# A change to a kernel

A Trainium2 kernel in raw Bass. Each change is traced through the code before it is run; then its result is given, and at the end why.

## The inputs

From the reference program:

~~~python
D_MODEL = 1024
BATCH = 1
SEQ = 2048
DEPTH = 1
DEC_BATCH = 8
DEC_SEQ = 8
PAST_LEN = 4096
PAGE_SIZE = 128
HEAD_DIM = 64
H_A = 4
H_B = 6
H_C = 6
D_A = H_A * HEAD_DIM
D_B = H_B * HEAD_DIM
D_C = H_C * HEAD_DIM
D_MIX = D_A + D_B + D_C
D_FF = 4 * D_MODEL
DILATIONS = ((128, 1), (512, 4), (2048, 16))
MAX_WINDOW = 2048
BLK = 128
MLSTM_CHUNK = 128
RMS_EPS = 1e-6
SB_BIAS_INIT = -8.0
PROJ_SIZES = (D_A, D_A, D_A, D_A, H_A, H_A, D_B, D_B, D_B, D_C, D_C, D_C)
PROJ_COLS = sum(PROJ_SIZES)
kernel_name = 'hymba_mlstm_dilated_stickbreaking_step'
_drawn_inputs = setup_inputs
def setup_inputs(seed: int = 0) -> dict:
    key = jax.random.key(seed)
    ks = jax.random.split(key, 24)
    nrm = jax.random.normal
    n_pages = PAST_LEN // PAGE_SIZE
    n_phys = (DEC_BATCH * n_pages * 5) // 4
    wb = min(MAX_WINDOW, PAST_LEN)
    page_table = jax.random.permutation(ks[9], n_phys)[:DEC_BATCH * n_pages]
    page_table = page_table.reshape(DEC_BATCH, n_pages).astype(jnp.int32)
    return {
        'x_prompt': nrm(ks[0], (BATCH, SEQ, D_MODEL), jnp.float32),
        'x_sample': nrm(ks[1], (DEC_BATCH, DEC_SEQ, D_MODEL), jnp.float32),
        'state_mlstm_c': 0.1 * nrm(ks[2], (DEPTH, DEC_BATCH, H_A, HEAD_DIM, HEAD_DIM), jnp.float32),
        'state_mlstm_n': 0.5 * nrm(ks[3], (DEPTH, DEC_BATCH, H_A, HEAD_DIM), jnp.float32),
        'state_mlstm_m': 0.5 * nrm(ks[4], (DEPTH, DEC_BATCH, H_A), jnp.float32),
        'cache_win_k': nrm(ks[5], (DEPTH, DEC_BATCH, wb, H_B, HEAD_DIM), jnp.float32),
        'cache_win_v': nrm(ks[6], (DEPTH, DEC_BATCH, wb, H_B, HEAD_DIM), jnp.float32),
        'cache_sb_k': nrm(ks[7], (DEPTH, n_phys, PAGE_SIZE, H_C, HEAD_DIM), jnp.float32),
        'cache_sb_v': nrm(ks[8], (DEPTH, n_phys, PAGE_SIZE, H_C, HEAD_DIM), jnp.float32),
        'page_table': page_table,
        'w_in': nrm(ks[10], (DEPTH, D_MODEL, PROJ_COLS), jnp.float32) * D_MODEL ** -0.5,
        'b_igate': 0.1 * nrm(ks[11], (DEPTH, H_A), jnp.float32),
        'b_fgate': 3.0 + 0.1 * nrm(ks[12], (DEPTH, H_A), jnp.float32),
        'b_sb': SB_BIAS_INIT + 0.1 * nrm(ks[21], (DEPTH, H_C), jnp.float32),
        'g_mlstm': 1.0 + 0.05 * nrm(ks[13], (DEPTH, D_A), jnp.float32),
        'w_out': nrm(ks[14], (DEPTH, D_MIX, D_MODEL), jnp.float32) * D_MIX ** -0.5,
        'g_pre_mix': 1.0 + 0.05 * nrm(ks[15], (DEPTH, D_MODEL), jnp.float32),
        'g_post_mix': 1.0 + 0.05 * nrm(ks[16], (DEPTH, D_MODEL), jnp.float32),
        'g_pre_mlp': 1.0 + 0.05 * nrm(ks[17], (DEPTH, D_MODEL), jnp.float32),
        'g_post_mlp': 1.0 + 0.05 * nrm(ks[18], (DEPTH, D_MODEL), jnp.float32),
        'w_up': nrm(ks[19], (DEPTH, D_MODEL, D_FF), jnp.float32) * D_MODEL ** -0.5,
        'w_down': nrm(ks[20], (DEPTH, D_FF, D_MODEL), jnp.float32) * D_FF ** -0.5,
    }
def setup_inputs(seed=0):
    import zlib
    import numpy as np
    out = dict(_drawn_inputs(seed))
    spreads = {}
    factors = {'b_sb': 8.0}
    for name, (base, spread) in spreads.items():
        noise = np.random.default_rng([zlib.crc32(name.encode()), seed]).standard_normal(out[name].shape)
        drawn = base * np.exp(spread * noise) if base else spread * noise
        out[name] = __import__('jax').numpy.asarray(drawn.astype(out[name].dtype))
    for name, factor in factors.items():
        out[name] = (out[name] * factor).astype(out[name].dtype)
    return out
~~~

## The kernel

This version passes the check below. Parts that the changes do not touch are left out, as marked.

~~~python
from contextlib import ExitStack
import concourse.bass as bass
from concourse import mybir
F32 = mybir.dt.float32
F32R = mybir.dt.float32r
I32 = mybir.dt.int32
ALU = mybir.AluOpType
ACT = mybir.ActivationFunctionType
AX = mybir.AxisListType
P = 128
D = 1024
KD = D // P
HD = 64
HA, HB, HC = 4, 6, 6
NA, NB, NC = HA * HD, HB * HD, HC * HD
SEQ = 2048
NT = SEQ // P
DB, DT = 8, 8
NS = DB * DT
# ... lines 20 to 23 left out
PAGES, PAGE = 32, 128
# ... lines 25 to 36 left out
GA, GC, GB = 0, 4, 10
GROUPS = 16
class Mem:
    def __init__(self, nc, ctx, phase, kept=False):
# ... lines 41 to 46 left out
    def sb(self, name, shape, dt=F32):
        return self.ctx.enter_context(self.nc.sbuf_tensor(f"{self.phase}_{name}", shape, dt))
    def at(self, name, shape, place, dt=F32):
        n = 4
        for x in shape[1:]:
            n *= x
        tile = self.nc.alloc_sbuf_tensor_at(f"{self.phase}_{name}", shape, dt, offset=place[0])
        place[0] += -(-n // 32) * 32
        assert place[0] <= place[1]
        return tile
    def ps(self, name, shape):
        return self.ctx.enter_context(self.nc.psum_tensor(f"{self.phase}_{name}", shape, F32))
    def sem(self, name):
        self.sems.append(self.nc.alloc_semaphore(f"{self.phase}_{name}"))
        return self.sems[-1]
# ... lines 62 to 72 left out
def project_phase(nc, A, S, O, F):
    TILES = NT + 1
    WIDE = 3 * NC
    with ExitStack() as ctx:
# ... lines 77 to 85 left out
        ident = m.sb("ident", [P, P])
        X = [m.sb(f"X{i}", [P, D]) for i in range(2)]
        early = [nc.sbuf_base - 8 * D, nc.sbuf_base]
# ... lines 89 to 96 left out
        ms = m.sb("ms", [P, TILES])
# ... lines 98 to 102 left out
        E1, NCH, RX = HD + 1, NT, 3
# ... lines 104 to 181 left out
        y_out = [m.sem(f"y_out{i}") for i in range(2)]
# ... lines 183 to 189 left out
        consts = m.sem("consts")
# ... lines 191 to 309 left out
        def _(sp):
# ... lines 311 to 394 left out
            def result(c):
                sp.wait_ge(yc_ok, c + 1)
                sp.dma_start(S["yT"][0:2, :, c * P:(c + 1) * P].rearrange("g p t -> p g t"), YT[c % 2][:, :, :]).then_inc(y_out[c % 2], 16)
# ... lines 398 to 403 left out
            for v in range(3 * TILES):
# ... lines 405 to 427 left out
                if p == 2 and t == 4:
                    sp.dma_start(O["p_m"][0:1, :], mr[0:1, NCH, :]).then_inc(o_out, 16)
                if p == 2 and t in (5, 7, 9, 11):
                    F.load(sp, S, (t - 5) // 2)
# ... lines 432 to 444 stand in the diff
            for s in range(2):
# ... lines 446 to 541 left out
        def _(dve):
# ... lines 543 to 553 left out
            def low(t):
                dve.wait_ge(hi_ok, t + 1)
                for h in range(2):
                    if t == NT:
                        x = HH[t % 3][:, 4 * h:4 * h + 4, NS:P]
                        ins = dve.tensor_tensor(x, HP[:, h, :].rearrange("p (k t) -> p k t", k=4)[:, :, NS:P], x.bitcast(F32), ALU.subtract)
                        continue
                    ins = dve.tensor_tensor(HL[t % 3][:, 4 * h:4 * h + 4, :], HP[:, h, :].rearrange("p (k t) -> p k t", k=4),
                                            HH[t % 3][:, 4 * h:4 * h + 4, :].bitcast(F32), ALU.subtract)
                ins.then_inc(lo_ok, 1)
                if t == 0:
                    for k in range(2, KD):
                        first_low(k)
                dve.wait_ge(ms_ok, t + 1)
                dve.reciprocal(rs[:, t:t + 1], ms[:, t:t + 1]).then_inc(rs_ok, 1)
# ... lines 569 to 668 left out
            def turned_out(c):
                dve.wait_ge(yt_ok, c + 1)
                if c >= 2:
                    dve.wait_ge(y_out[c % 2], 16 * (c // 2))
                for g in range(2):
                    ins = dve.tensor_copy(YT[c % 2][:, g, :], pY[g][:, 0, :])
                ins.then_inc(yc_ok, 1)
# ... lines 676 to 717 left out
            for t in range(TILES):
# ... lines 719 to 732 left out
                    state(t)
# ... lines 734 to 742 stand in the diff
            def turn_tile(t):
# ... lines 744 to 874 left out
class FirstPair:
    CH = 512
# ... lines 877 to 879 left out
        self.first = self.last - 8 * SEQ - 32
        place = [self.first, self.last]
        self.Q, self.K, self.bsb = m.at("Q", [P, SEQ], place), m.at("K", [P, SEQ], place), m.at("bsb", [P, HC], place)
        self.first_in = [m.sem(f"first_in{i}") for i in range(4)]
# ... lines 884 to 888 left out
def stick_prompt_phase(nc, A, S, O, F):
    CH, QT_ = 512, 4
# ... lines 891 to 893 left out
    LEAD, TURN, NZ, NR, NW, NT_ = 2, 5, 4, 6, 3, 4
# ... lines 895 to 913 left out
        Q = [F.Q, m.sb("Q1", [P, SEQ])]
        K = [F.K, m.sb("K1", [P, SEQ])]
        V = [m.sb(f"V{i}", [P, SEQ // P, P]) for i in range(2)]
        PR = [m.sb(f"PR{i}", [P, QT_, 2, CH + 1]) for i in range(2)]
        W = [m.sb(f"W{i}", [P, QT_, 2, CH]) for i in range(NW)]
        T = [m.sb(f"T{i}", [P, CH]) for i in range(NT_)]
        m.sb("apart", [P, (F.last - nc.sbuf_base + 3) // 4])
        G = [m.sb(f"G{i}", [P, CH]) for i in range(NR)]
        R = [m.sb(f"R{i}", [P, CH + 1]) for i in range(NR)]
        YS = [m.sb(f"YS{i}", [P, CH]) for i in range(2)]
        ident = m.sb("ident", [P, P])
# ... lines 925 to 928 left out
        ZP = [m.ps(f"ZP{i}", [P, CH]) for i in range(NZ)]
# ... lines 930 to 932 left out
        consts = m.sem("consts")
        b_in, first_in = F.b_in, F.first_in
# ... lines 935 to 947 left out
        y_ok = m.sem("y_ok")
        y_out = [m.sem(f"y_out{i}") for i in range(2)]
# ... lines 950 to 1126 left out
def dilated_prompt_phase(nc, A, S, O, T):
# ... lines 1128 to 1176 left out
    with ExitStack() as ctx:
        m = Mem(nc, ctx, "pb")
        Q = [m.sb(f"Q{i}", [P, SEQ]) for i in range(3)]
        K = [m.sb(f"K{i}", [P, SEQ]) for i in range(3)]
# ... lines 1181 to 1190 left out
        FN = m.sb("FN", [P, SEQ])
        RD = m.sb("RD", [P, SEQ])
        mask = m.sb("mask", [P, 2 * P])
        assert nc.sbuf_base <= T.first
        AC = [m.ps(f"AC{i}", [P, 512]) for i in range(4)]
        ST = m.ps("ST", [P, 2, 512])
# ... lines 1197 to 1202 stand in the diff
        r_in = [m.sem(f"r_in{i}") for i in range(2)]
# ... lines 1204 to 1206 left out
        first_in = [m.sem(f"first_in{i}") for i in range(4)]
# ... lines 1208 to 1217 left out
        fn_ok = m.sem("fn_ok")
        ln_ok = m.sem("ln_ok")
        rd_ok = m.sem("rd_ok")
        y_ok = m.sem("y_ok")
        y_out = T.y_out
        block = ctx.enter_context(nc.Block())
        def found(a):
            return ST if a < LEAD and a % 2 else SA
        def upto(h, j):
            return CY * h + j + 1
        def kept(h):
            return slice(h % 2 * HD, (h % 2 + 1) * HD)
# ... lines 1230 to 1232 left out
        def _(sp):
            def load_qk(h):
                g, d, i = h // 2, slice(h % 2 * HD, (h % 2 + 1) * HD), h % 3
                if h >= 3:
                    sp.wait_ge(st_ok, upto(h - 3, CY - 1))
                if h == 0:
# ... lines 1239 to 1245 stand in the diff
                    for a in range(2):
                        sp.dma_start(dst[a * HD:(a + 1) * HD, :], src[d, 0:SEQ]).then_inc(qk_in[i], 16)
# ... lines 1248 to 1268 left out
            def spread(h):
# ... lines 1270 to 1273 left out
                if h >= 2:
# ... lines 1275 to 1281 stand in the diff
            load_v(0)
            for h in range(HB):
# ... lines 1284 to 1301 left out
        def _(pool):
# ... lines 1303 to 1313 left out
            def select(j):
# ... lines 1315 to 1317 left out
                ins = pool.affine_select(out=x[:, :, 0:P], in_=x[:, :, 0:P], compare_op=ALU.is_ge, fill=0.0, base=0,
                                         pattern=[[0, 2], [1, P]], channel_multiplier=-1)
                n = sum(width(b, u) == 2 * P for u in us)
                if n:
                    ins = pool.affine_select(out=x[:, 0:n, P:], in_=x[:, 0:n, P:], compare_op=ALU.is_ge, fill=0.0, base=0,
                                             pattern=[[0, n], [-1, P]], channel_multiplier=1)
                ins.then_inc(sel_ok, 1)
            def output(h, k, selected):
                c = slice(k * 512, (k + 1) * 512)
                pool.wait_ge(rd_ok, 4 * h + k + 1)
                pool.wait_ge(sel_ok, selected)
                pool.tensor_tensor(RD[kept(h), c], FN[kept(h), c], RD[kept(h), c], ALU.mult).then_inc(y_ok, 1)
                pool.wait_ge(y_ok, 4 * h + k + 1)
            for j in range(TOTAL):
# ... lines 1332 to 1341 stand in the diff
                x = EX[j % NE]
# ... lines 1343 to 1390 left out
        def _(dve):
# ... lines 1392 to 1450 left out
                    total(done // CY, (done % CY - 17) // 2)
# ... lines 1452 to 1457 stand in the diff
                return slice(i * HALF, (i + 1) * HALF)
            def natural(a):
                h, (b, us) = a // CY, ahead(a)
# ... lines 1461 to 1506 left out
class SampleState:
# ... lines 1508 to 1510 left out
        place = [nc.sbuf_usable_end // 32 * 32 - 19 * 1024, nc.sbuf_usable_end // 32 * 32]
        self.first = place[0]
# ... lines 1513 to 1515 left out
        self.C0 = m.at("C0", [HD + 1, DB, HA, HD], place)
# ... lines 1517 to 1520 left out
        self.ident = m.at("ident", [P, P], place)
# ... lines 1522 to 1527 left out
        self.y_out = m.sem("y_out")
# ... lines 1529 to 1542 left out
    def build(self, pool):
# ... lines 1544 to 1554 left out
        pool.affine_select(out=self.ident[:, :], in_=self.ident[:, :], compare_op=ALU.not_equal, fill=1.0, base=0,
                           pattern=[[-1, P]], channel_multiplier=1)
        pool.affine_select(out=self.bcol[:, :, :], in_=self.bcol[:, :, :], compare_op=ALU.is_ge, fill=0.0, base=0,
                           pattern=[[-DT, DB], [1, NS]], channel_multiplier=0).then_inc(self.built, 1)
        pool.wait_ge(self.built, 2)
        pool.affine_select(out=self.bcol[:, :, :], in_=self.bcol[:, :, :], compare_op=ALU.is_ge, fill=0.0, base=DT - 1,
                           pattern=[[DT, DB], [-1, NS]], channel_multiplier=0).then_inc(self.built, 1)
        pool.wait_ge(self.built, 3)
        pool.affine_select(out=self.tri[:, :], in_=self.tri[:, :], compare_op=ALU.is_ge, fill=0.0, base=0,
                           pattern=[[1, NS]], channel_multiplier=-1)
        pool.affine_select(out=self.mask[:, :], in_=self.mask[:, :], compare_op=ALU.is_ge, fill=NEG, base=0,
                           pattern=[[-1, NS]], channel_multiplier=1)
        pool.affine_select(out=self.blk[:, :], in_=self.blk[:, :], compare_op=ALU.is_ge, fill=0.0, base=0,
                           pattern=[[-DT, DB]], channel_multiplier=1)
        pool.affine_select(out=self.blast[:, :], in_=self.blast[:, :], compare_op=ALU.is_equal, fill=0.0, base=-(DT - 1),
                           pattern=[[-DT, DB]], channel_multiplier=1).then_inc(self.built, 1)
        pool.wait_ge(self.built, 4)
        pool.affine_select(out=tri, in_=tri, compare_op=ALU.is_ge, fill=0.0, base=0,
                           pattern=[[-DT, n], [0, DT]], channel_multiplier=1)
        pool.affine_select(out=mask, in_=mask, compare_op=ALU.is_ge, fill=NEG, base=DT - 1,
                           pattern=[[DT, n], [0, DT]], channel_multiplier=-1)
        pool.affine_select(out=last, in_=last, compare_op=ALU.is_equal, fill=0.0, base=-(DT - 1),
                           pattern=[[-DT, n], [0, DT]], channel_multiplier=1)
        pool.affine_select(out=self.blk[:, :], in_=self.blk[:, :], compare_op=ALU.is_ge, fill=0.0, base=DT - 1,
                           pattern=[[DT, DB]], channel_multiplier=-1).then_inc(self.built, 1)
# ... lines 1580 to 1583 left out
class CachedWindow:
    NK, TL, HW, STORES = 3, 10, 32, 16 * 5
    def __init__(self, nc, ctx):
        m = Mem(nc, ctx, "cw")
        self.K = [m.sb(f"K{i}", [P, self.TL, NB]) for i in range(self.NK)]
        self.V = [m.sb(f"V{i}", [P, self.TL, NB]) for i in range(self.NK)]
        self.k_in = [m.sem(f"k_in{i}") for i in range(self.NK)]
# ... lines 1591 to 1598 stand in the diff
        pool.memset(fold[:, :], 0.0).then_inc(self.consts, 1)
        pool.wait_ge(self.consts, 1)
        pool.affine_select(out=ident[:, :], in_=ident[:, :], compare_op=ALU.not_equal, fill=1.0, base=0,
                           pattern=[[-1, P]], channel_multiplier=1).then_inc(self.consts, 1)
        for c in range(P // HW):
            pool.wait_ge(self.consts, 2 + c)
            pool.affine_select(out=fold[:, :], in_=fold[:, :], compare_op=ALU.not_equal, fill=1.0, base=-c * HW,
                               pattern=[[-1, HW]], channel_multiplier=1).then_inc(self.consts, 1)
# ... lines 1607 to 1612 left out
def mlstm_sample_phase(nc, A, S, O, W, T):
    E1, ROUNDS = HD + 1, 4
    with ExitStack() as ctx:
        m = Mem(nc, ctx, "ms")
        m.adopt(T.mem)
        m.sb("skip", [P, DB * PAGES])
# ... lines 1619 to 1624 stand in the diff
        f, nf, ig, lf, bb, aa, am, gg, ng, dn, sq, rs = (
# ... lines 1626 to 1651 left out
        dec_ps, dec_ok, old_ok, new_ps, new_ok = (m.sem(x) for x in ("dec_ps", "dec_ok", "old_ok", "new_ps", "new_ok"))
        inter, intra, num_v, h_ok, hs_ok, ssq_ok, ln_ok, rs_ok = (
            m.sem(x) for x in ("inter", "intra", "num_v", "h_ok", "hs_ok", "ssq_ok", "ln_ok", "rs_ok"))
        y2_ok, y3_ok, yt_ps, yt_ok = (m.sem(x) for x in ("y2_ok", "y3_ok", "yt_ps", "yt_ok"))
        block = ctx.enter_context(nc.Block())
        @block.gpsimd
        def _(pool):
            pool.memset(CT[:, :, :, :], 0.0).then_inc(zero_ok, 1)
            for g in range(2):
                pool.tensor_tensor(QM[:, g, :, :], T.QT[:, g, None, :].broadcast_to([P, DB, NS]), T.bcol[:, :, :], ALU.mult).then_inc(qm_ok, 1)
            W.build(pool)
# ... lines 1663 to 1671 left out
        def _(sp):
            for b in range(W.NK):
                W.load(sp, b, W.K, A["cache_win_k"], W.k_in)
                W.load(sp, b, W.V, A["cache_win_v"], W.v_in)
            sp.wait_ge(T.y_out, 16 * HB)
            sp.wait_ge(mr_ok, 1)
# ... lines 1678 to 1685 stand in the diff
            def state(q):
                act.wait_ge(turned, q + 1)
                for h in range(2):
                    half = slice(h * HD, (h + 1) * HD)
# ... lines 1690 to 1712 left out
            act.wait_ge(og_a, 2)
# ... lines 1714 to 1719 stand in the diff
            act.wait_ge(ln_ok, 1)
            act.activation(rs[:, :], rs[:, :], ACT.Exp, scale=-0.5).then_inc(rs_ok, 1)
            act.wait_ge(yt_ok, 1)
            for c in range(2):
                act.dma_start(S["yT"][0:2, :, SEQ + c * NS:SEQ + (c + 1) * NS].rearrange("g p t -> p g t"), YT[:, :, :]).then_inc(W.out, 16)
# ... lines 1725 to 1859 left out
class PagedCache:
    NP, NG, EARLY = 8, 4, 4
# ... lines 1862 to 1865 left out
        self.K = [W.K[2], W.K[0], W.K[1], m.sb("K3", [P, self.NP, NC])]
# ... lines 1867 to 1892 left out
def dilated_sample_phase(nc, A, S, O, W, G):
    PAIRS, HT_, TL, HW = 3, 2 * DT, W.TL, 32
    R, KEYS = PAIRS * HW, TL * P
    COLS_ = KEYS + DT
# ... lines 1897 to 1899 left out
    NK, FA, FV = W.NK, (NBANK + 1) // 2, NBANK // 2
# ... lines 1901 to 1912 stand in the diff
        nm = [m.sb(f"nm{i}", [R, 1]) for i in range(2)]
        den = [m.sb(f"den{i}", [R, 1]) for i in range(2)]
# ... lines 1915 to 1930 stand in the diff
            pool.wait_ge(G.t_in, 16)
            for i, q in enumerate((3, 0, 1, 2)):
                pages = G.pages_of(mybir.EngineType.Pool, 0, q)
                pool.wait_ge(ok["av"], DB - G.EARLY + i + 1)
                G.load(pool, G.V, A["cache_sb_v"], G.v_in, pages, q)
        @block.sync
        def _(sp):
# ... lines 1938 to 1941 left out
            sp.wait_ge(G.t_in, 16)
            sp.wait_ge(W.out, W.STORES)
            for i, q in enumerate((3, 0, 1, 2)):
                pages = G.pages_of(mybir.EngineType.SP, 0, q)
                sp.wait_ge(ok["kt_ps"], (DB - G.EARLY + i + 1) * NBANK)
# ... lines 1947 to 1955 stand in the diff
                for i in banks:
                    g, (a, n) = i // 3, SPANS[i % 3]
                    act.wait_ge(ok["kt_ps"], b * NBANK + i + 1)
                    act.activation(KT[b % 2][:, g, a * P:(a + n) * P], KTP[0][:, 0:n * P], ACT.Copy).then_inc(ok["kt_a"], 1)
            keys(0, range(0, NBANK, 2))
            for b in range(DB):
# ... lines 1962 to 1968 left out
                act.wait_ge(ok["pt"], 3 * b + 2)
                act.activation(PT[s][:, 4:8, :], PTP[1][:, 0:4 * R].rearrange("p (r c) -> p r c", c=R), ACT.Copy).then_inc(ok["ptc_a"], 1)
                if b and b - 1 + NK < DB:
                    act.wait_ge(ok["av"], b)
# ... lines 1973 to 1985 stand in the diff
                                        QL[half, :, :].rearrange("p g (b t) -> p g b t", t=DT), SCALE, None, ALU.mult)
            ins.then_inc(ok["qd"], 1)
# ... lines 1988 to 1991 left out
                    dve.tensor_copy(KT[b % 2][:, g, a * P:(a + n) * P], KTP[1][:, 0:n * P]).then_inc(ok["kt_v"], 1)
            def output(b):
                dve.wait_ge(ok["av"], b + 1)
                if b >= 2:
                    dve.wait_ge(ok["fold"], b - 1)
                dve.tensor_copy(YS[b % 2][:, :], YP[:, :]).then_inc(ok["ys"], 1)
            def divide(b):
                dve.wait_ge(ok["fold"], b + 1)
                dve.wait_ge(ok["rd"], b + 1)
# ... lines 2001 to 2007 stand in the diff
                if b >= 2:
                    dve.wait_ge(ok["pt"], 3 * (b - 1))
                dve.tensor_tensor_reduce(out=Z[s][:, :], in0=ZP[0:R, 0:COLS_], in1=MW[:, :], scale=1.0, scalar=-3e38,
                                         op0=ALU.add, op1=ALU.max, accum_out=mx[s][:, :]).then_inc(ok["zm"], 1)
                dve.wait_ge(ok["zm"], b + 1)
                dve.tensor_scalar(nm[s][:, :], mx[s][:, :], -1.0, None, ALU.mult).then_inc(ok["nm"], 1)
# ... lines 2014 to 2018 left out
                dve.tensor_copy(PT[s][:, 0:4, :], PTP[0][:, 0:4 * R].rearrange("p (r c) -> p r c", c=R)).then_inc(ok["ptc_v"], 1)
                dve.wait_ge(ok["pt"], 3 * b + 3)
                dve.tensor_copy(PT[s][0:DT, 10, :], PTP[0][0:DT, 2 * R:3 * R])
                dve.tensor_copy(PT[s][:, 8:10, :], PTP[0][:, 0:2 * R].rearrange("p (r c) -> p r c", c=R)).then_inc(ok["ptc_v"], 1)
                if b:
                    divide(b - 1)
                dve.wait_ge(ok["ptc_a"], b + 1)
                dve.reciprocal(rd[s][:, :], PTP[1][0:HW, 4 * R:4 * R + PAIRS]).then_inc(ok["rd"], 1)
# ... lines 2027 to 2036 stand in the diff
            pe.wait_ge(W.consts, 6)
# ... lines 2038 to 2059 left out
            def weights(b):
                s = b % 2
                pe.wait_ge(ok["e"], b + 1)
                for i, (a, n) in enumerate(TB):
# ... lines 2064 to 2074 left out
                    if i == 1:
                        for g in range(PAIRS):
                            ins = pe.matmul(PTP[1][0:HW, 4 * R + g:4 * R + g + 1], ident[0:R, g * HW:(g + 1) * HW], den[s][:, :], start=True, stop=True)
                    ins.then_inc(ok["pt"], 1)
            def values(b):
# ... lines 2080 to 2086 stand in the diff
                    pe.wait_ge(ok["ys"], b)
                for quad in range(0, TL + 1, 4):
                    for g in range(PAIRS):
                        for j in range(quad, min(quad + 4, TL + 1)):
# ... lines 2091 to 2095 left out
                ins.then_inc(ok["av"], 1)
            def folded(b):
                pe.wait_ge(ok["ys"], b + 1)
                pe.wait_ge(ok["kt_v"], min(b + 3, DB) * FV)
# ... lines 2100 to 2105 stand in the diff
                logits(b)
                if b + 1 < DB:
                    turn(b + 1)
# ... lines 2109 to 2123 stand in the diff
    BANKS = 3
    FROM_ACT = (0, 2, 4)
    with ExitStack() as ctx:
        m = Mem(nc, ctx, "sc")
# ... lines 2128 to 2130 left out
        QL = m.sb("QL", [P, PAIRS, NS])
        KN = m.sb("KN", [P, PAIRS, NS])
# ... lines 2133 to 2138 left out
        EE = m.sb("E", [P, NP, C])
# ... lines 2140 to 2142 left out
        T = [m.sb(f"T{i}", [P, NP, PAIRS, HW]) for i in range(2)]
        SI = m.sb("SI", [P, DB, C])
        YS = m.sb("YS", [P, DB, NC])
        YN = m.sb("YN", [P, DB, PAIRS, HT_])
        YA = m.sb("YA", [P, PAIRS, NS])
# ... lines 2148 to 2155 stand in the diff
        ZT = m.ps("ZT", [P, 4 * P])
        Z2 = [m.ps(f"Z2{i}", [P, 4 * P]) for i in range(2)]
        APB = m.ps("AP", [P, 512])
        YP = m.ps("YP", [P, NC])
        consts = m.sem("consts")
        passed = m.sem("passed")
        passed_pool = m.sem("passed_pool")
        q_in = m.sem("q_in")
        b_in = m.sem("b_in")
        new_in = m.sem("new_in")
# ... lines 2166 to 2168 left out
        kt_ps = m.sem("kt_ps")
        kt_a = m.sem("kt_a")
        kt_v = m.sem("kt_v")
# ... lines 2172 to 2183 left out
        av_ok = m.sem("av_ok")
        ys_ok = m.sem("ys_ok")
        fin_ok = m.sem("fin_ok")
        yc_ok = m.sem("yc_ok")
        assert nc.sbuf_base <= E.ahead
        y_out = E.s_out
        block = ctx.enter_context(nc.Block())
        qs, ks = S["qkT"][GC:GC + 3, :, SEQ:SEQ + NS], S["qkT"][GC + 3:GC + 6, :, SEQ:SEQ + NS]
        def copied(eng, u):
            a = sum((6 * (u // 6) + j) <= u for j in FROM_ACT) + len(FROM_ACT) * (u // 6)
            if u % 6 in FROM_ACT:
                eng.wait_ge(kt_a, a)
            else:
                eng.wait_ge(kt_v, u + 1 - a)
        AP_ = APB[:, 0:NP * C].rearrange("p (r c) -> p r c", c=C)
        FIN = APB[:, NP * C:NP * C + C].rearrange("p (g c) -> p g c", g=PAIRS)
        def folded(n):
# ... lines 2201 to 2228 stand in the diff
                    wait_apart(pool, av_ok, b * NG + (q - NG + 1), passed_pool)
                    G.load(pool, VP, A["cache_sb_v"], v_in, pages, q)
# ... lines 2231 to 2243 left out
        def _(act):
# ... lines 2245 to 2267 left out
            for n in range(N):
# ... lines 2269 to 2282 left out
                if n == 0:
# ... lines 2284 to 2289 stand in the diff
        @block.vector
        def _(dve):
# ... lines 2292 to 2335 left out
            dve.tensor_copy(BB[:, 1:NP, :], BB[:, 0:1, :].broadcast_to([P, NP - 1, C])).then_inc(bb_ok, 1)
            dve.wait_ge(bb_ok, 1)
# ... lines 2338 to 2344 stand in the diff
            dve.wait_ge(zn_ok, 2)
# ... lines 2346 to 2390 left out
        def _(pe):
            def new_logits():
                pe.wait_ge(qd_ok, 1)
                for g in range(PAIRS):
# ... lines 2395 to 2401 stand in the diff
                pe.wait_ge(new_in, 16)
                pe.wait_ge(tn_ok, 1)
                for g in range(PAIRS):
                    ins = pe.matmul(APB[:, g * P:(g + 1) * P].rearrange("p (b c) -> p b c", c=HT_), VN[:, g * P:(g + 1) * P],
# ... lines 2406 to 2449 left out
            def values(n):
# ... lines 2451 to 2455 left out
                for quad in range(0, NP, 4):
                    for g in range(PAIRS):
                        for c in range(4):
                            ins = pe.matmul(YP[c * HW:(c + 1) * HW, g * P:(g + 1) * P], T[s][:, quad + c, g, :], VP[q][:, quad + c, g * P:(g + 1) * P],
# ... lines 2460 to 2466 stand in the diff
            for n in range(N):
# ... lines 2468 to 2489 left out
class FirstChunk:
    CH, H, EARLY = 704, 352, 3
# ... lines 2492 to 2495 left out
        H, low, top = self.H, -(-nc.sbuf_base // 32) * 32, nc.sbuf_usable_end // 32 * 32
        self.TH, self.TL = [None] * 4, [None] * 4
        self.first = top - 8 * 7 * 4 * H
# ... lines 2499 to 2502 left out
        self.low = low
# ... lines 2504 to 2511 left out
        self.ahead = top - 12 * D
        early = [self.ahead, top]
        self.W = [m.at(f"W{i}", [P, D], early) for i in range(2)]
# ... lines 2515 to 2526 left out
        for half in range(2):
# ... lines 2528 to 2556 left out
def mix_out_phase(nc, A, S, O, E):
    with ExitStack() as ctx:
# ... lines 2559 to 2561 left out
        W = E.W + [m.sb(f"W{i}", [P, D]) for i in range(2, 6)]
# ... lines 2563 to 2567 left out
        ident = m.sb("ident", [P, P])
# ... lines 2569 to 2574 left out
        H = [m.sb(f"H{i}", [P, KD, P]) for i in range(2)]
# ... lines 2576 to 2584 left out
        consts = m.sem("consts")
# ... lines 2586 to 2694 left out
        def _(dve):
            def low(t):
# ... lines 2697 to 2706 stand in the diff
            dve.wait_ge(g_in, 32)
# ... lines 2708 to 2767 left out
def mlp_phase(nc, A, S, O, E):
    CH, H = 704, 352
    NCH = (SEQ + NS) // CH
    TILES = NT + 1
    PAIRS, GRP = KF // 2, 2
    NG = PAIRS // GRP
# ... lines 2774 to 2818 left out
        TH, TL, WU, wu_in = E.TH, E.TL, E.WU, E.wu_in
        m.sb("apart", [P, (E.low + 16 * D - nc.sbuf_base + 3) // 4])
        g_post = m.sb("g_post", [P, D])
        eps = m.sb("eps", [P, 1])
        ident = m.sb("ident", [P, P])
# ... lines 2824 to 2837 left out
        consts = m.sem("consts")
# ... lines 2839 to 2866 left out
        y_ok = m.sem("y_ok")
        y_out = m.sem("y_out")
# ... lines 2869 to 3145 left out
            def low(w):
                if w >= len(units):
                    return
                dve.wait_ge(wh_ok, w + 1)
                dve.tensor_tensor(WL[w % RW][:, :, :], weight_block(w), WH[w % RW][:, :, :].bitcast(F32), ALU.subtract).then_inc(wl_ok, 1)
# ... lines 3151 to 3306 left out
def build(nc, A, O):
    S = {name: nc.dram_tensor(f"scratch_{name}", shape, F32).ap() for name, shape in (
        ("nat", (TP, NATC)),
        ("xh", (NT + 1, P, D)),
        ("xl", (NT + 1, P, D)),
        ("qkT", (GROUPS, P, TP)),
        ("bm", (HB, 3, SEQ)),
# ... lines 3314 to 3317 left out
    with ExitStack() as whole:
        E = FirstChunk(nc, whole)
        with ExitStack() as ctx:
            F = FirstPair(nc, ctx)
            project_phase(nc, A, S, O, F)
            stick_prompt_phase(nc, A, S, O, F)
        with ExitStack() as ctx:
            with ExitStack() as inner:
                T = SampleState(nc, inner)
                dilated_prompt_phase(nc, A, S, O, T)
                W = CachedWindow(nc, ctx)
# ... lines 3329 to 3335 stand in the diff
        ("state_c", "state_mlstm_c", (DB, HA, HD, HD)), ("state_n", "state_mlstm_n", (DB, HA, HD)),
# ... lines 3337 to 3357 left out
    arrays, A, O = {}, {}, {}
# ... lines 3359 to 3364 left out
        O[name] = nc.dram_tensor(f"out_{name}", shape, F32, kind="ExternalOutput").ap()
# ... lines 3366 to 3368 left out
~~~

## The check

Each version is built for the chip and then run in the instruction-level simulator with its race detector on. The run must end, and the outputs must be finite and agree with the reference within bounds. A version can fail by a data race, a semaphore race, a deadlock, NaN or inf, wrong values, a read of memory that it has not written, or a refusal by the build. The simulator fills memory that was never written with NaN and refuses most reads of bytes that still belong to an earlier tile.

## Change 1, to the kernel above

~~~diff
--- before.py
+++ after.py
@@ -432,13 +432,14 @@
                 if p == 2 and t == 13:
                     sp.dma_start(F.bsb[:, :], row_bcast(A["b_sb"], P)).then_inc(F.b_in, 16)
             store(3 * TILES - 1)
-            for c in range(NCH - 3, NCH):
+            for c in range(NCH - 3, NCH - 1):
                 result(c)
             sp.wait_ge(uc_ok, 1)
             for odd in range(2):
                 cols = slice(odd * HD, (odd + 1) * HD)
                 sp.dma_start(O["p_c"].rearrange("(a b) e d -> b e a d", b=2)[odd], UC[0:HD, odd:HA:2, cols]).then_inc(o_out, 16)
                 sp.dma_start(O["p_n"].rearrange("(a b) d -> b a d", b=2)[odd:odd + 1], UC[HD:E1, odd:HA:2, cols]).then_inc(o_out, 16)
+            result(NCH - 1)
             sp.wait_ge(o_out, 16 * 5)
             for s in range(2):
                 sp.wait_ge(y_out[s], 16 * (NCH // 2))
@@ -734,9 +735,9 @@
                 if 2 <= t:
                     turned_out(t - 2)
                 heads(v, 1)
-            turned_out(NCH - 1)
             dve.wait_ge(tail, 1)
             dve.tensor_copy(UC[0:E1, :, :], pU[0:E1, :, :]).then_inc(uc_ok, 1)
+            turned_out(NCH - 1)
         @block.tensor
         def _(pe):
             pe.wait_ge(consts, 2)
@@ -1197,6 +1198,7 @@
         SA = m.ps("SA", [P, 2, 512])
         consts = m.sem("consts")
         ones_ok = m.sem("ones_ok")
+        yv_ok = m.sem("yv_ok")
         qk_in = [m.sem(f"qk_in{i}") for i in range(3)]
         v_in = [m.sem(f"v_in{i}") for i in range(2)]
         m_out = [m.sem(f"m_out{i}") for i in range(2)]
@@ -1239,7 +1241,7 @@
                     for c in range(4):
                         cols = slice(c * 512, (c + 1) * 512)
                         for dst, src in ((Q[0], S["qkT"][GB]), (K[0], S["qkT"][GB + 3])):
-                            for a in range(2):
+                            for a in range(2 if c or dst is Q[0] else 0):
                                 sp.dma_start(dst[a * HD:(a + 1) * HD, cols], src[d, cols]).then_inc(first_in[c], 16)
                     return
                 for dst, src in ((Q[i], S["qkT"][GB + g]), (K[i], S["qkT"][GB + 3 + g])):
@@ -1275,7 +1277,9 @@
                     sp.wait_ge(sub_ok, upto(h - 2, CY - 1))
                 sp.dma_start(MB[s][:, :], row_bcast(S["bm"][h, 2, :], P)).then_inc(mb_in[s], 16)
             def store(h):
-                sp.wait_ge(y_ok, 4 * h + 4)
+                sp.wait_ge(y_ok, 4 * h + (4 if h < HB - 1 else 2))
+                if h == HB - 1:
+                    sp.wait_ge(yv_ok, 2)
                 sp.dma_start(S["yT"][NA // P + h // 2, kept(h), 0:SEQ], RD[kept(h), :]).then_inc(y_out, 16)
             load_qk(0)
             load_qk(1)
@@ -1332,10 +1336,12 @@
                 select(j)
                 if j >= CY and j % CY in (8, 10, 12, 14):
                     output(j // CY - 1, (j % CY - 8) // 2, j + 1)
-            for k in range(4):
+            for k in range(2):
                 output(HB - 1, k, TOTAL)
         @block.scalar
         def _(act):
+            for a in range(2):
+                act.dma_start(K[0][a * HD:(a + 1) * HD, 0:512], S["qkT"][GB + 3][0:HD, 0:512]).then_inc(first_in[0], 16)
             act.preload_act_table_set("natural_log_exp_and_others")
             def weights(j):
                 b, us = pair(j)
@@ -1452,6 +1458,11 @@
             for done in range(TOTAL - LAG - 2, TOTAL):
                 if done % CY in (17, 19, 21, 23):
                     total(done // CY, (done % CY - 17) // 2)
+            for k in range(2, 4):
+                c = slice(k * 512, (k + 1) * 512)
+                dve.wait_ge(rd_ok, 4 * HB - 4 + k + 1)
+                dve.wait_ge(fn_ok, 4 * HB - 4 + k + 1)
+                dve.tensor_tensor(RD[kept(HB - 1), c], FN[kept(HB - 1), c], RD[kept(HB - 1), c], ALU.mult).then_inc(yv_ok, 1)
         @block.tensor
         def _(pe):
             def rows(i):
@@ -1591,8 +1602,22 @@
         self.v_in = [m.sem(f"v_in{i}") for i in range(self.NK)]
         self.ident = m.sb("ident", [P, P])
         self.fold = m.sb("fold", [P, self.HW])
+        self.YA = m.sb("YA", [P, 3, NS])
         self.consts = m.sem("consts")
         self.out = m.sem("out")
+        self.q_in = m.sem("q_in")
+        self.mask_in = m.sem("mask_in")
+        self.y_out = m.sem("y_out")
+        self.first = nc.sbuf_base + 4 * DB * PAGES + 2 * 4 * PagedCache.NP * NC
+        place = [self.first, self.first + 4 * (2 * 3 * NS + self.TL * P + 32)]
+        self.QL = m.at("QL", [P, 3, NS], place)
+        self.KN = m.at("KN", [P, 3, NS], place)
+        self.MW = m.at("MW", [96, self.TL * P + DT], place)
+        self.end = place[0]
+    def queries(self, eng, A, S):
+        for g, x in ((GB, self.QL), (GB + 3, self.KN)):
+            eng.dma_start(x[:, :, :], S["qkT"][g:g + 3, :, SEQ:SEQ + NS].rearrange("g p t -> p g t")).then_inc(self.q_in, 16)
+        eng.dma_start(self.MW[:, :], A["window_mask"]).then_inc(self.mask_in, 16)
     def build(self, pool):
         ident, fold, HW = self.ident, self.fold, self.HW
         pool.memset(ident[:, :], 0.0)
@@ -1619,6 +1644,8 @@
         C1 = m.sb("C1", [E1, DB, HA, HD])
         YT = m.sb("YT", [P, 2, NS])
         m1 = m.sb("m1", [NS, HA])
+        assert nc.sbuf_base <= W.first
+        m.sb("apart", [P, (W.end - nc.sbuf_base + 3) // 4])
         eps = m.sb("eps", [NS, 1])
         gm = T.gm
         CT = m.sb("CT", [P, DB, HA, HD + 1])
@@ -1678,8 +1705,8 @@
             sp.dma_start(O["s_m"][:, :], m1[0:NS:DT, :]).then_inc(W.out, 16)
             for h in range(HA):
                 sp.wait_ge(new_ok, h + 1)
+            sp.dma_start(O["s_n"].rearrange("(a b) h d -> a b h d", a=1), C1[HD:E1, :, :, :]).then_inc(W.out, 16)
             sp.dma_start(O["s_c"].rearrange("b h e d -> e (b h) d"), C1[0:HD, :, :, :].rearrange("e b h d -> e (b h) d")).then_inc(W.out, 16)
-            sp.dma_start(O["s_n"].rearrange("(a b) h d -> a b h d", a=1), C1[HD:E1, :, :, :]).then_inc(W.out, 16)
         @block.scalar
         def _(act):
             act.preload_act_table_set("natural_log_exp_and_others")
@@ -1714,6 +1741,7 @@
             act.activation(OG[:, :, :], OG[:, :, :], ACT.Exp, scale=-1.0).then_inc(og_ok, 1)
             act.wait_ge(dec_ps, 1)
             act.activation(dec[:, :, :], pB[0:E1, 64:64 + DB * HA].rearrange("p (b h) -> p b h", b=DB), ACT.Copy).then_inc(dec_ok, 1)
+            W.queries(act, A, S)
             act.wait_ge(eps_ok, 1)
             act.wait_ge(ssq_ok, 1)
             act.activation(rs[:, :], sq[:, :], ACT.Ln, scale=1.0 / HD, bias=eps[:, :]).then_inc(ln_ok, 1)
@@ -1901,12 +1929,11 @@
     with ExitStack() as ctx:
         m = Mem(nc, ctx, "sd")
         K, V, k_in, v_in = W.K, W.V, W.k_in, W.v_in
+        assert nc.sbuf_base <= W.first
+        m.sb("apart", [P, (W.end - nc.sbuf_base + 3) // 4])
         KT = [m.sb(f"KT{i}", [P, PAIRS, KEYS]) for i in range(2)]
-        QL = m.sb("QL", [P, PAIRS, NS])
-        KN = m.sb("KN", [P, PAIRS, NS])
         VN = m.sb("VN", [DT, DB, NB])
         QD = m.sb("QD", [P, DB, PAIRS, HW])
-        MW = m.sb("MW", [R, COLS_])
         Z = [m.sb(f"Z{i}", [R, COLS_]) for i in range(2)]
         PT = [m.sb(f"PT{i}", [P, TL + 1, R]) for i in range(2)]
         mx = [m.sb(f"mx{i}", [R, 1]) for i in range(2)]
@@ -1915,16 +1942,17 @@
         rd = [m.sb(f"rd{i}", [HW, PAIRS]) for i in range(2)]
         YS = [m.sb(f"YS{i}", [P, NB]) for i in range(2)]
         YN = m.sb("YN", [HW, DB, PAIRS, P])
-        YA = m.sb("YA", [P, PAIRS, NS])
-        ident, fold = W.ident, W.fold
+        ident, fold, QL, KN, MW, YA = W.ident, W.fold, W.QL, W.KN, W.MW, W.YA
         KTP = [m.ps(f"KTP{i}", [P, 4 * P]) for i in range(2)]
         ZP = m.ps("ZP", [P, 3 * 4 * P])
         PTP = [m.ps(f"PTP{i}", [P, 4 * P]) for i in range(2)]
         YP = m.ps("YP", [P, NB])
-        names = ["q_in", "new_in", "qd", "qdz", "kt_ps", "kt_a", "kt_v", "z", "zm", "nm", "e", "pt", "ptc_a", "ptc_v", "rd", "av", "ys", "fold", "yn", "fin", "y"]
+        EB, C0 = 5, 1288
+        early = ZP[:, C0:C0 + EB * PAIRS * HT_].rearrange("p (b g c) -> p g b c", g=PAIRS, b=EB)
+        late = PTP[1][:, 0:PAIRS * (DB - EB) * HT_].rearrange("p (b g c) -> p g b c", g=PAIRS, b=DB - EB)
+        names = ["new_in", "qd", "qdz", "kt_ps", "kt_a", "kt_v", "z", "zm", "nm", "e", "pt", "ptc_a", "ptc_v", "rd", "av", "ys", "fold", "yn", "fin", "y"]
         ok = {x: m.sem(x + "_ok") for x in names}
         passed = m.sem("passed")
-        y_out = m.sem("y_out")
         block = ctx.enter_context(nc.Block())
         @block.gpsimd
         def _(pool):
@@ -1947,9 +1975,6 @@
                 G.load(sp, G.K, A["cache_sb_k"], G.k_in, pages, q)
         @block.scalar
         def _(act):
-            for g, x in ((GB, QL), (GB + 3, KN)):
-                act.dma_start(x[:, :, :], S["qkT"][g:g + 3, :, SEQ:SEQ + NS].rearrange("g p t -> p g t")).then_inc(ok["q_in"], 16)
-            act.dma_start(MW[:, :], A["window_mask"]).then_inc(ok["new_in"], 16)
             act.dma_start(VN[:, :, :], O["s_wv"][:, WIN - DT:WIN, :].rearrange("b t c -> t b c")).then_inc(ok["new_in"], 16)
             act.preload_act_table_set("natural_log_exp_and_others")
             def keys(b, banks):
@@ -1973,13 +1998,12 @@
                     W.load(act, b - 1 + NK, V, A["cache_win_v"], v_in)
             act.wait_ge(ok["y"], 1)
             for c in range(2):
-                act.dma_start(S["yT"][2:5, :, SEQ + c * NS:SEQ + (c + 1) * NS].rearrange("g p t -> p g t"), YA[:, :, :]).then_inc(y_out, 16)
-            act.wait_ge(y_out, 32)
+                act.dma_start(S["yT"][2:5, :, SEQ + c * NS:SEQ + (c + 1) * NS].rearrange("g p t -> p g t"), YA[:, :, :]).then_inc(W.y_out, 16)
         @block.vector
         def _(dve):
             dve.memset(QD[:, :, :, :], 0.0).then_inc(ok["qdz"], 1)
             dve.wait_ge(ok["qdz"], 1)
-            dve.wait_ge(ok["q_in"], 32)
+            dve.wait_ge(W.q_in, 32)
             for h in range(2):
                 half = slice(h * HD, (h + 1) * HD)
                 ins = dve.tensor_scalar(QD[half, :, :, h * DT:(h + 1) * DT].rearrange("p b g t -> p g b t"),
@@ -2001,7 +2025,7 @@
                 dve.tensor_tensor(YN[:, b, :, :], KTP[1][0:HW, 0:NB].rearrange("p (g c) -> p g c", g=PAIRS),
                                   rd[b % 2][:, :, None].broadcast_to([HW, PAIRS, P]), ALU.mult).then_inc(ok["yn"], 1)
             keys(0)
-            dve.wait_ge(ok["new_in"], 32)
+            dve.wait_ge(W.mask_in, 16)
             for b in range(DB):
                 s = b % 2
                 dve.wait_ge(ok["z"], b + 1)
@@ -2027,10 +2051,10 @@
             output(DB - 1)
             divide(DB - 1)
             dve.wait_ge(ok["fin"], 1)
-            fin = PTP[1][:, 0:PAIRS * DB * HT_].rearrange("p (g b c) -> p g b c", g=PAIRS, b=DB)
-            for h in range(2):
-                half = slice(h * HD, (h + 1) * HD)
-                ins = dve.tensor_copy(YA[half, :, :].rearrange("p g (b t) -> p g b t", t=DT), fin[half, :, :, h * DT:(h + 1) * DT])
+            for fin, b, e in ((early, 0, EB), (late, EB, DB)):
+                for h in range(2):
+                    half = slice(h * HD, (h + 1) * HD)
+                    ins = dve.tensor_copy(YA[half, :, b * DT:e * DT].rearrange("p g (b t) -> p g b t", t=DT), fin[half, :, :, h * DT:(h + 1) * DT])
             ins.then_inc(ok["y"], 1)
         @block.tensor
         def _(pe):
@@ -2080,7 +2104,7 @@
                 s = b % 2
                 pe.wait_ge(v_in[b % NK], (b // NK + 1) * 48)
                 if b == 0:
-                    pe.wait_ge(ok["new_in"], 32)
+                    pe.wait_ge(ok["new_in"], 16)
                 pe.wait_ge(ok["ptc_v"], 2 * b + 2)
                 pe.wait_ge(ok["ptc_a"], b + 1)
                 if b:
@@ -2100,6 +2124,12 @@
                 if b:
                     pe.wait_ge(ok["yn"], b)
                 pe.matmul(KTP[1][0:HW, 0:NB], fold[:, :], YS[b % 2][:, :], start=True, stop=True).then_inc(ok["fold"], 1)
+            def final(b):
+                pe.wait_ge(ok["yn"], b + 1)
+                for g in range(PAIRS):
+                    out = early[:, g, b, :] if b < EB else late[:, g, b - EB, :]
+                    ins = pe.matmul(out, YN[0:HT_, b, g, :], ident[0:HT_, 0:HT_], start=True, stop=True)
+                return ins
             turn(0)
             pe.wait_ge(ok["qd"], 1)
             for b in range(DB):
@@ -2109,15 +2139,15 @@
                 weights(b)
                 if b:
                     folded(b - 1)
+                if 2 <= b < EB + 2:
+                    final(b - 2)
                 values(b)
+            pe.wait_ge(ok["rd"], DB)
+            for b in range(EB, DB - 1):
+                final(b)
             folded(DB - 1)
-            pe.wait_ge(ok["yn"], DB)
-            fin = PTP[1][:, 0:PAIRS * DB * HT_].rearrange("p (g b c) -> p g b c", g=PAIRS, b=DB)
-            for g in range(PAIRS):
-                for b in range(DB):
-                    ins = pe.matmul(fin[:, g, b, :], YN[0:HT_, b, g, :], ident[0:HT_, 0:HT_], start=True, stop=True)
-            ins.then_inc(ok["fin"], 1)
-def stick_sample_phase(nc, A, S, O, G, E):
+            final(DB - 1).then_inc(ok["fin"], 1)
+def stick_sample_phase(nc, A, S, O, W, G, E):
     NP, PAIRS, HT_ = G.NP, 3, 2 * DT
     NG, C = PAGES // NP, PAIRS * HT_
     N, HW = DB * NG, 32
@@ -2148,8 +2178,7 @@
         ZN = [m.sb(f"ZN{i}", [NS, DB, C]) for i in range(2)]
         EN, AN, TN = (m.sb(x, [NS, DB, C]) for x in ("EN", "AN", "TN"))
         maskn = m.sb("maskn", [NS, DB, HT_])
-        ident = m.sb("ident", [P, P])
-        fold = m.sb("fold", [P, HW])
+        ident, fold = W.ident, W.fold
         ntri = m.sb("ntri", [P, P])
         nones = m.sb("nones", [P, P])
         KTP = [m.ps(f"KTP{i}", [P, 4, P]) for i in range(BANKS)]
@@ -2201,28 +2230,19 @@
             return n // NG - 1 if n % NG == 1 and n > NG else None
         @block.gpsimd
         def _(pool):
-            pool.memset(ident[:, :], 0.0)
-            pool.memset(fold[:, :], 0.0)
             pool.memset(maskn[:, :, :], 0.0)
             for t in (ntri, nones):
                 ins = pool.memset(t[:, :], -1.0)
             ins.then_inc(consts, 1)
             pool.wait_ge(consts, 1)
-            pool.affine_select(out=ident[:, :], in_=ident[:, :], compare_op=ALU.not_equal, fill=1.0, base=0,
-                               pattern=[[-1, P]], channel_multiplier=1).then_inc(consts, 1)
             pool.affine_select(out=ntri[:, :], in_=ntri[:, :], compare_op=ALU.is_ge, fill=0.0, base=0,
                                pattern=[[-1, P]], channel_multiplier=1).then_inc(consts, 1)
-            pool.wait_ge(consts, 3)
             new = maskn[:, :, :].rearrange("p b (h t) -> p b h t", h=2)
             pool.affine_select(out=new, in_=new, compare_op=ALU.is_ge, fill=NEG, base=0,
                                pattern=[[-DT, DB], [0, 2], [0, DT]], channel_multiplier=1).then_inc(consts, 1)
-            pool.wait_ge(consts, 4)
+            pool.wait_ge(consts, 3)
             pool.affine_select(out=new, in_=new, compare_op=ALU.is_gt, fill=NEG, base=0,
                                pattern=[[DT, DB], [0, 2], [1, DT]], channel_multiplier=-1).then_inc(consts, 1)
-            for c in range(P // HW):
-                pool.wait_ge(consts, 5 + c)
-                pool.affine_select(out=fold[:, :], in_=fold[:, :], compare_op=ALU.not_equal, fill=1.0, base=-c * HW,
-                                   pattern=[[-1, HW]], channel_multiplier=1).then_inc(consts, 1)
             with pool.Fori(1, DB) as b:
                 for q in range(NG):
                     pages = G.pages_of(mybir.EngineType.Pool, b, q)
@@ -2284,6 +2304,7 @@
                     act.wait_ge(an_ok, 1)
                     act.activation(TN[:, :, :], AN[:, :, :], ACT.Exp).then_inc(tn_ok, 1)
             weights(N - 1)
+            act.wait_ge(W.y_out, 32)
             for half in range(2):
                 act.wait_ge(yc_ok, 1)
                 act.dma_start(S["yT"][5:8, :, SEQ + half * NS:SEQ + (half + 1) * NS].rearrange("g p t -> p g t"), YA[:, :, :]).then_inc(y_out, 16)
@@ -2338,7 +2359,7 @@
             dve.wait_ge(zp_ok, 1)
             dve.tensor_tensor(ZN[0][:, :, :], AP_[0:NS, :, :], BB[0:NS, :, :], ALU.add).then_inc(zn_ok, 1)
             dve.wait_ge(zn_ok, 1)
-            dve.wait_ge(consts, 5)
+            dve.wait_ge(consts, 4)
             for g in range(PAIRS):
                 ins = dve.tensor_tensor(ZN[1][:, :, g * HT_:(g + 1) * HT_], ZN[0][:, :, g * HT_:(g + 1) * HT_], maskn[:, :, :], ALU.add)
             ins.then_inc(zn_ok, 1)
@@ -2395,7 +2416,7 @@
                     ins = pe.matmul(AP_[0:NS, :, g * HT_:(g + 1) * HT_], KN[:, g, :], QD[:, :, g, 0:HT_], start=True, stop=True)
                 ins.then_inc(zp_ok, 1)
             def new_sums():
-                pe.wait_ge(consts, 9)
+                pe.wait_ge(consts, 2)
                 pe.wait_ge(si_ok, 1)
                 pe.matmul(AP_[0:NS, :, :], ntri[0:NS, 0:NS], SI[0:NS, :, :], start=True, stop=True).then_inc(ap_ok, 1)
             def new_values():
@@ -2460,7 +2481,6 @@
                                             start=(q == 0 and quad == 0 and g == 0), stop=(q == NG - 1 and quad == NP - 4),
                                             skip_group_check=True)
                 ins.then_inc(av_ok, 1)
-            pe.wait_ge(consts, 2)
             turn(0, (0, 1, 2))
             new_logits()
             turn(0, (3, 4, 5))
@@ -2697,10 +2717,11 @@
                 s = t % 2
                 dve.wait_ge(yh_ok, t + 1)
                 dve.tensor_tensor(YL[s][:, :, :], y_tile(t)[:, :, :], YH[s][:, :, :].bitcast(F32), ALU.subtract).then_inc(yl_ok, 1)
-            low(0)
             for half in range(2):
                 cols = slice(half * 512, half * 512 + 512)
                 for k in range(KD):
+                    if half == 0 and k == 1:
+                        low(0)
                     dve.wait_ge(wh_ok, half * KD + k + 1)
                     dve.tensor_tensor(WL[:, k, cols], W[k][:, cols], WH[:, k, cols].bitcast(F32), ALU.subtract).then_inc(wl_ok, 1)
             low(1)
@@ -3329,7 +3350,7 @@
                 mlstm_sample_phase(nc, A, S, O, W, T)
             G = PagedCache(nc, ctx, W, A["cache_sb_k"].shape[0])
             dilated_sample_phase(nc, A, S, O, W, G)
-            stick_sample_phase(nc, A, S, O, G, E)
+            stick_sample_phase(nc, A, S, O, W, G, E)
         mix_out_phase(nc, A, S, O, E)
         mlp_phase(nc, A, S, O, E)
 _INS = [("x_prompt", "x_prompt", (SEQ, D)), ("x_sample", "x_sample", (NS, D)),
~~~

### Trace

1. Hunks in order.
- project: `result(NCH - 1)` goes after the UC stores, and `turned_out(NCH - 1)` after the UC copy.
- dilated prompt: new `yv_ok`; K[0] columns 0:512 load from the scalar queue (`first_in[0]`); the last two output quarters go to VectorE.
- CachedWindow: YA, QL, KN, MW, and semaphores `q_in`, `mask_in`, `y_out`.
- mlstm sample: an assert and a pad, s_n before s_c, and `W.queries`.
- dilated sample: shared buffers, `early` in ZP, `late` in PTP[1], `final(b)`, and `new_in` down to 16.
- stick sample: ident and fold from W, `consts` renumbered, a `W.y_out` wait.
- mix_out: `low(0)` after the first weight. build passes W.

2. Project, NCH = 16. The loop sends c = 13, 14, then 15 after the UC stores. c = 15 waits `yc_ok` 16 and increments `y_out[1]` to 8·16, which the final wait on 16·8 meets. VectorE now waits `tail` before copying pY. Could TensorE need `yc_ok` 16 before `tail`? The lines that raise `tail` are left out; no printed line makes that edge. SP and VectorE both place UC before chunk 15, so they agree with each other.

3. First load of the prompt window. For c = 0, K is skipped on SP (`range(0)`) and ACT issues two DMAs with rows 0:64; d for h = 0 is also 0:64. `first_in[0]` still totals 4·16 = 64. Each DMA writes its own half of K[0]. Completion order does not matter for a full-count wait.

4. Last head, h = 5. Pool does k = 0, 1, so `y_ok` ends at 22; `store(5)` waits 20 + 2 = 22 and `yv_ok` 2. VectorE waits `rd_ok` and `fn_ok` 23, then 24, by the same 4h+k+1 formula Pool uses for `rd_ok`. Both inputs start at partition 64, so the Trainium skill's hang with inputs in different quadrants does not arise. Pool and VectorE touch different columns. For h < 5, `store` still waits 4h+4 ≤ 20.

5. Placement in CachedWindow. With b0 = `nc.sbuf_base`, first = b0 + 1024 + 2·4·8·384 = b0 + 25600. QL and KN take 768 bytes each, MW 1288·4 = 5152, in all 6688, against a reservation of 4·(384+1280+32) = 6784. The inner assert holds. MW is [96, 1288], which equals R = 3·32 by COLS_ = 1280 + 8.

6. mlstm phase: skip 1024, C1 8192, YT 512, m1 rounded to 32: b0 + 9760, below first. The pad reaches W.end, so no later tensor of the phase lies under QL, KN or MW. Growth from the pad is about 25600 + 6688 − 9760 = 22528 bytes; the total cannot be formed, but K and V take 92160 and the visible others are small. Could the shifted tensors, or the query loads, meet RD, whose stores are still in flight on `T.y_out`? RD's offset hangs on left-out allocations. The printed lines do not settle it; RD is allocated after Q, K and other buffers, close before the assert against T.first. It stays as a residual risk.

7. PagedCache after mlstm: the formula expects a 1024-byte table plus K3 and a V3 of 12288 each, giving exactly W.first; `assert nc.sbuf_base <= W.first` then holds with equality. C1 at b0+1024..9216 lies under K3, whose load waits `W.out` ≥ 80 on SP; V3 starts at b0+13312, clear of it. The swap of s_n and s_c keeps five increments.

8. Dilated sample loads. VectorE waits `W.q_in` 32 before QD; TensorE waits `qd` 1, which covers KN as well. MW is read after `mask_in` 16. VN alone now raises `new_in`, 16, matching TensorE's wait. YA sits in W's own allocation, so its unfinished store survives the phase.

9. `early` spans ZP columns 1288 to 1288 + 5·3·16 = 1528, inside 1536, in the bank with logits columns 1024:1288. Does `final(b-2)` collide with VectorE reading ZP? In trip b = 2, `weights(2)` waits `e` 3, which comes after the reduce raised `zm` 3. The next ZP read follows `z` 4, raised by `logits(3)` later on TensorE, and matmuls finish in program order. Later logits with start=True clear bits over the bank, not data, as the Trainium skill's PSUM page states; each `early` slice is one start/stop matmul, so its data stays.

10. Order and deadlock: b = 2 needs `yn` 1; `folded(1)`, just before, already waits `yn` 1. b = 6 runs `final(4)` with `yn` 5, again the wait of `folded(5)`. b = 7 runs none. Five finals fill b = 0..4.

11. Tail. `rd` 8 comes after the reciprocal, which itself waited `ptc_a` 8, so both readers of PTP[1] are done. `final(5)` and `final(6)` need `yn` 6 and 7; `divide(6)` runs in VectorE trip 7 before `rd` 8, and `folded(6)` preceded it. Then `folded(7)` waits `ys` 8, `divide(7)` raises `yn` 8, and `final(7)` raises `fin`. `late` is 144 columns. VectorE reads both after `fin`; shapes [64,3,5,8] and [64,3,3,8] match the YA slices 0:40 and 40:64.

12. Stick sample. `consts` goes: memsets 1, ntri 2, first mask select 3, second 4. `new_sums` waits 2, VectorE 4; Pool waits 3 before the second select on the same bytes. No printed wait exceeds 4. ident and fold were complete before TensorE's `W.consts` 6 in the preceding phase. Space: W gains 768 for YA, this phase loses 512 + 128, net 128 bytes against E.ahead; the total cannot be formed. ACT waits `W.y_out` 32, two DMAs.

13. mix_out: VectorE waits `wh_ok` 1, then `yh_ok` 1. Both come from operands already loaded; nothing printed makes `wh_ok` 1 depend on `yl_ok`. `low(0)` still precedes `low(1)`.

14. Nothing certain fails. The riskiest new access is `final(b-2)` in ZP's live bank, closed by `pe.wait_ge(ok["e"], b + 1)`. What remains are the shifted sample buffers against RD's unfinished store, and asserts with little visible slack. The forecast is a pass.

Verdict before the run: it passes the check (chance of passing: 75 in 100).

### Result

The version passed the check. It also gave the right result on a Trainium2 chip.

## Why change 1 passed

A near version failed with a semaphore race:

~~~text
SemaphoreRace: DVE (I-16110) increments semaphore 151:pb_y_ok from 22 to 23 and is not ordered after Pool (I-14549)'s wait for it >= 21, which can be met by Pool (I-14546) (incremented it to 21) and also by this update: on hardware the wait may pass after either.
~~~

From that version to this one (the hunks that bear on the fault; 8 others are left out):

~~~diff
--- before.py
+++ after.py
@@ -1199,4 +1199,5 @@
         consts = m.sem("consts")
         ones_ok = m.sem("ones_ok")
+        yv_ok = m.sem("yv_ok")
         qk_in = [m.sem(f"qk_in{i}") for i in range(3)]
         v_in = [m.sem(f"v_in{i}") for i in range(2)]
@@ -1278,5 +1278,7 @@
                 sp.dma_start(MB[s][:, :], row_bcast(S["bm"][h, 2, :], P)).then_inc(mb_in[s], 16)
             def store(h):
-                sp.wait_ge(y_ok, 4 * h + 4)
+                sp.wait_ge(y_ok, 4 * h + (4 if h < HB - 1 else 2))
+                if h == HB - 1:
+                    sp.wait_ge(yv_ok, 2)
                 sp.dma_start(S["yT"][NA // P + h // 2, kept(h), 0:SEQ], RD[kept(h), :]).then_inc(y_out, 16)
             load_qk(0)
@@ -1461,5 +1463,5 @@
                 dve.wait_ge(rd_ok, 4 * HB - 4 + k + 1)
                 dve.wait_ge(fn_ok, 4 * HB - 4 + k + 1)
-                dve.tensor_tensor(RD[kept(HB - 1), c], FN[kept(HB - 1), c], RD[kept(HB - 1), c], ALU.mult).then_inc(y_ok, 1)
+                dve.tensor_tensor(RD[kept(HB - 1), c], FN[kept(HB - 1), c], RD[kept(HB - 1), c], ALU.mult).then_inc(yv_ok, 1)
         @block.tensor
         def _(pe):
~~~

The easiest break was the last head of the prompt window, where two engines now write quarters of one RD half. Pool still does k = 0, 1 and raises `y_ok` to 4·5 + 2 = 22; VectorE does k = 2, 3 and raises a counter of its own, `.then_inc(yv_ok, 1)`. The store waits on both: `4 * h + (4 if h < HB - 1 else 2)`, which is 22, and `sp.wait_ge(yv_ok, 2)`.

The near version had VectorE raise `y_ok` instead. Pool waits on that same semaphore after each product, `pool.wait_ge(y_ok, 4 * h + k + 1)`, which is 21 for k = 0. The message names that wait, Pool's own increment to 21 and the DVE increment from 22 to 23: nothing orders the DVE update after Pool's wait or after the Pool increments that the wait counts, so either could satisfy it. The rule behind the message: an increment that a `>=` wait does not count, but that can also meet it, must be ordered after that wait or after the increments that it counts. With `yv_ok` each counter has one writer.

VectorE's products wait for `rd_ok` and `fn_ok`, Pool's for `rd_ok` and `sel_ok`, and the two engines touch different columns.

The trace in hindsight. Step 4 decided it, though only by naming the split counts: it added up `y_ok` 22 and `yv_ok` 2 but did not say that Pool's own wait on `y_ok` is why a second semaphore is needed. Steps 9 to 11 close the other large risk, the finals in ZP and PTP[1]. Step 2 (`tail`), step 6 (RD's store against the shifted buffers) and step 12 (space) rested on left-out lines; the pass settles those doubts for the checked run.

To carry over. When part of a loop's work moves to another engine, check every wait on the semaphore it raises, the old engine's own waits included: a second, unordered writer of that counter can meet them.
